# A change to a kernel

A Trainium2 kernel in raw Bass. Each change is traced through the code before it is run; then its result is given, and at the end why.

## The inputs

From the reference program:

~~~python
D_MODEL = 2048
BATCH = 1
SEQ = 256
DEPTH = 1
N_MIXERS = 4
MEM_LEN = 256
RMS_EPS = 1e-6
NEG = -1e30
BIG = 1e30
SSD_EXPAND = 2
SSD_D_INNER = SSD_EXPAND * D_MODEL
SSD_HEAD_DIM = 64
SSD_N_HEADS = SSD_D_INNER // SSD_HEAD_DIM
SSD_N_GROUPS = 8
SSD_HPG = SSD_N_HEADS // SSD_N_GROUPS
SSD_D_STATE = 128
SSD_CONV = 4
SSD_CHUNK = 128
SSD_CONV_DIM = SSD_D_INNER + 2 * SSD_N_GROUPS * SSD_D_STATE
SSD_IN_DIM = SSD_D_INNER + SSD_CONV_DIM + SSD_N_HEADS
NSA_HEAD_DIM = 128
NSA_N_HEADS = D_MODEL // NSA_HEAD_DIM
NSA_KV_GROUPS = 4
NSA_HPG = NSA_N_HEADS // NSA_KV_GROUPS
NSA_KV_DIM = NSA_KV_GROUPS * NSA_HEAD_DIM
NSA_CMP_BLOCK = 32
NSA_CMP_STRIDE = 16
NSA_CMP_HIDDEN = 256
NSA_SLC_BLOCK = 64
NSA_TOPK = 16
NSA_N_LOCAL = 2
NSA_WINDOW = 512
NSA_Q_BLOCK = 64
NSA_WIN_Q_BLOCK = 128
NSA_IN_DIM = NSA_N_HEADS * NSA_HEAD_DIM + 6 * NSA_KV_DIM + 3 * NSA_N_HEADS
SGU_CHUNK = 128
SGU_WIDTH = 2 * D_MODEL
SGU_GROUPS = 8
SGU_GROUP_DIM = SGU_WIDTH // SGU_GROUPS
XA_HEADS = 4
def setup_inputs(seed=0):
    out = dict(first_inputs(seed))
    for name, value in second_inputs(seed + 1).items():
        if name != "x":
            out[name + "_2"] = value
    return out
def setup_inputs(seed=0):
    import zlib
    import numpy as np
    out = dict(_drawn_inputs(seed))
    spreads = {}
    factors = {'ffn_conv_b': 3.42,
     'kv_norm_g_2': 8.0,
     'fgate_b_2': 64.0,
     'norm1_g_2': 5.354,
     'norm2_g_2': 8.0,
     'conv_b_2': 8.0,
     'final_g_2': 7.958}
    for name, (base, spread) in spreads.items():
        noise = np.random.default_rng([zlib.crc32(name.encode()), seed]).standard_normal(out[name].shape)
        drawn = base * np.exp(spread * noise) if base else spread * noise
        out[name] = __import__('jax').numpy.asarray(drawn.astype(out[name].dtype))
    for name, factor in factors.items():
        out[name] = (out[name] * factor).astype(out[name].dtype)
    return out
~~~

## The kernel

This version passes the check below. Parts that the changes do not touch are left out, as marked.

~~~python
from contextlib import ExitStack
import numpy as np
import concourse.bass as bass
from concourse import mybir
F32 = mybir.dt.float32
F32R = mybir.dt.float32r
ALU = mybir.AluOpType
ACT = mybir.ActivationFunctionType
AX_X = mybir.AxisListType.X
P = 128
L = 256
TT = L // P
D = 2048
KC = D // P
BLK = 512
# ... lines 16 to 19 left out
GROUPS, HPG, HD, NST = 8, 8, 64, 128
HEADS = GROUPS * HPG
# ... lines 22 to 43 left out
SCALE = float(P) ** -0.5
# ... lines 45 to 133 left out
class Chain:
    def __init__(self, eng, sem):
        self.eng, self.sem, self.n, self.reg, self.per = eng, sem, 0, None, 0
    def __call__(self, ins):
        self.n += 1
        ins.then_inc(self.sem, 1)
        self.eng.wait_ge(self.sem, self.n if self.reg is None else self.reg * self.per + self.n)
# ... lines 141 to 150 left out
def program(nc, I, out):
    with ExitStack() as ctx:
        def sb(name, shape, dt=F32):
            return ctx.enter_context(nc.sbuf_tensor(name, shape, dt))
        def sem(name):
            return ctx.enter_context(nc.semaphore(name))
# ... lines 157 to 189 left out
        xdt = x[:, 2048:3072].rearrange("p (a n) -> p a n", a=TT)
        yg = x[:, 3072:4096].rearrange("p (a n) -> p a n", a=TT)
# ... lines 192 to 194 left out
        bd = big[:, 10752:11264]
        yt = big[:, 7168:8192]
        x_rows = yt.rearrange("p (t r s k i) -> p t r s k i", t=TT, r=2, s=2, k=4)
# ... lines 198 to 204 left out
        dte = vb[:, 384:448]
# ... lines 206 to 209 left out
        dt_bias, a_log, d_skip = (small[:, k * HEADS:(k + 1) * HEADS] for k in range(3))
        acsT = big[0:HEADS, 6400:6656]
        ssd_diag = big[:, 6656:6912].rearrange("p (a t) -> p a t", a=TT)
        sp_tmp = [big[:, 5376 + 128 * k:5376 + 128 * (k + 1)] for k in range(8)]
        xa_kT = big[:, 4096:5120].rearrange(bank2, t=L)
        xa_v = big[:, 5120:6144].rearrange("p (a n) -> p a n", a=TT)
        xa_qT = big[:, 6144:7168].rearrange(bank2, t=L)
        xa_oT = big[:, 7168:8192].rearrange(bank2, t=L)
        prob = [u[:, 512 * k:512 * (k + 1)].rearrange("p (a s) -> p a s", a=TT) for k in range(2)]
        probT = [big[:, 8192 + 512 * h:8192 + 512 * (h + 1)] for h in range(XH)]
        mem_cols = [[big[:, 8192:9216], big[:, 9216:10240]], [big[:, 10240:11264], vb[:, 0:1024]]]
        aiqT = big[:, 0:2048].rearrange(bank2, t=L)
        a_vals = big[:, 0:2048].rearrange("p (a n) -> p a n", a=TT)
        bv = big[:, 0:2048].rearrange("p (a n) -> p a n", a=TT)
        w_uk = big[:, 2048:4096].rearrange("p (h r) -> p h r", h=AH)
        w_uv = big[:, 2048:4096].rearrange("p (h c d) -> p h c d", h=AH, c=2)
        bkT = big[:, 2048:4096].rearrange(bank2, t=L)
        a_keysT = big[:, 4096:6144].rearrange("p (h s) -> p h s", h=AH)
        skew = big[:, 6144:8192].rearrange("p (h s) -> p h s", h=AH)
        cum_rows = big[:, 6144:8192].rearrange("p (h s) -> p h s", h=BH)
        w_ukT = big[:, 8192:10240].rearrange("p (h c d) -> p h c d", h=AH, c=2)
        rl = [big[:, 8192 + 512 * k:8192 + 512 * k + P + L] for k in range(4)]
        mix_prob = [big[:, 8192 + 512 * k:8192 + 512 * (k + 1)].rearrange("p (a s) -> p a s", a=TT) for k in range(2)]
        mix_probT = [big[:, 9216 + 512 * (h % 2):9216 + 512 * (h % 2) + L + P] for h in range(AH)]
        mix_probT += [big[:, 4096 + 512 * h:4096 + 512 * h + L + P] for h in range(BH)]
        ckv = big[:, 10240:10752].rearrange("p (a r) -> p a r", a=TT)
        score = big[:, 10240:10752].rearrange("p (a s) -> p a s", a=TT)
        ckvT = big[:, 10752:11264].rearrange(bank2, t=L)
        aqT = x[:, 0:2048].rearrange(bank2, t=L)
        bqT = x[:, 2048:4096].rearrange(bank2, t=L)
        mixT = x[:, :].rearrange(bank2, t=L)
        odd = x[:, 0:2 * ODD].rearrange("p (a n) -> p a n", a=TT)
        aik2 = x[:, 768:1024].rearrange("p (a k n) -> p a k n", a=TT, k=2)
        onehot = x[0:NBUCKET, 1024:1536]
        line = x[0:AH, 1536:2048]
        kv_gain = x[:, 2048:2048 + RANK]
        table = x[0:NBUCKET, 2 * ODD:2 * ODD + AH]
        fg_bias = x[:, 2320:2320 + BH]
        fox_tmp = [x[:, 2400 + 16 * k:2416 + 16 * k] for k in range(8)]
        lf = x[:, 2560:2576].rearrange("p (a h) -> p a h", a=TT)
        mask = vb[:, 0:512].rearrange("p (a s) -> p a s", a=TT)
        aikT = vb[:, 512:768]
        head_bias = [big[:, 10752:10752 + P + L], vb[:, 512:512 + P + L]]
        iw = small[:, 128:160].rearrange("p (a h) -> p a h", a=TT)
        top8 = small[:, 160:176].rearrange("p (a k) -> p a k", a=TT)
        cumT = x[0:BH, 2816:3072]
        in2_diag = x[:, 3584:3840].rearrange("p (a t) -> p a t", a=TT)
        rstd_row = misc[:, :]
        rstd_diag = vb[:, 0:L].rearrange("p (a t) -> p a t", a=TT)
        gate_u, val_u = (u[:, s * 1024:(s + 1) * 1024].rearrange(bank2, t=L) for s in range(2))
        PB = [ctx.enter_context(nc.psum_tensor(f"PB{k}", [P, BLK], F32)) for k in range(4)]
        T = [ctx.enter_context(nc.psum_tensor(f"T{k}", [P, BLK], F32)) for k in range(4)]
        T2 = [t[:, :].rearrange(bank2, t=L) for t in T]
        acc = [PB, T]
        acsT_d = nc.dram_tensor("acsT_d", (HEADS, L), F32, kind="Internal").ap()
        x_d = nc.dram_tensor("x_d", (P, TT * D), F32, kind="Internal").ap()
        xs_d = nc.dram_tensor("xs_d", (P, 4 * L), F32, kind="Internal").ap()
        line_d = nc.dram_tensor("line_d", (AH, BLK), F32, kind="Internal").ap()
        cum_d = nc.dram_tensor("cum_d", (BH, L), F32, kind="Internal").ap()
        raw_landed = [sem(f"raw_landed{j}") for j in range(4)]
        c_landed = [sem(f"c_landed{j}") for j in range(4)]
        dt_landed = [sem(f"dt_landed{j}") for j in range(4)]
        odd_landed = [sem(f"odd_landed{j}") for j in range(4)]
        hi_ready, lo_ready = sem("hi_ready"), sem("lo_ready")
        quad_used = sem("quad_used")
        proj_evac = sem("proj_evac")
        tf = [sem(f"t{b}_full") for b in range(4)]
        te = [sem(f"t{b}_empty") for b in range(4)]
        xs_hi, xs_lo = sem("xs_hi"), sem("xs_lo")
        consts_ready, cols_ready = sem("consts_ready"), sem("cols_ready")
        rows0_landed, rows_landed = sem("rows0_landed"), sem("rows_landed")
        x_landed = [sem(f"x_landed{b}") for b in range(NB)]
        mem_landed = [sem(f"mem_landed{tt}") for tt in range(TT)]
        small_landed = sem("small_landed")
        sq_done, ms_done, rstd_done = sem("sq_done"), sem("ms_done"), sem("rstd_done")
        ph_full = [sem(f"ph{b}_full") for b in range(4)]
        ph_empty = [sem(f"ph{b}_empty") for b in range(4)]
        bank_done, bank_squared = sem("bank_done"), sem("bank_squared")
        h_hi_done = sem("h_hi_done")
        exp_asked, exp_done = sem("exp_asked"), sem("exp_done")
        da_ready, acsT_ready, acsT_stored = sem("da_ready"), sem("acsT_ready"), sem("acsT_stored")
        acs_landed, diff_made, diff_ready = sem("acs_landed"), sem("diff_made"), sem("diff_ready")
        decay_ready, m_ready = sem("decay_ready"), sem("m_ready")
        bc_tap, bc_ready, xs_tap, xc_ready = sem("bc_tap"), sem("bc_ready"), sem("xs_tap"), sem("xc_ready")
        bd_ready, yg_ready = sem("bd_ready"), sem("yg_ready")
        x_turned, x_stored, x_moved, xdt_ready = sem("x_turned"), [sem(f"x_stored{a}") for a in range(TT)], [sem(f"x_moved{a}") for a in range(TT)], sem("xdt_ready")
        y_turned, y_moved, yt_free = sem("y_turned"), sem("y_moved"), sem("yt_free")
        in2_low, in2_joined, in2_diag_ready = sem("in2_low"), [sem(f"in2_joined{a}") for a in range(2)], sem("in2_diag_ready")
        ssd_low, bc_joined, xs_joined = sem("ssd_low"), sem("bc_joined"), [sem(f"xs_joined{a}") for a in range(2)]
        bc_scaled, xs_scaled, bc_tapped, xs_tapped = sem("bc_scaled"), sem("xs_scaled"), sem("bc_tapped"), sem("xs_tapped")
        x_back, gain_landed, x_new, x_spilled = sem("x_back"), sem("gain_landed"), sem("x_new"), sem("x_spilled")
        gate_tap, val_tap, gate_act, ffn_mul = sem("gate_tap"), sem("val_tap"), sem("gate_act"), sem("ffn_mul")
        first_gate_full = sem("first_gate_full")
        diag_ready, row_full, row_taken = sem("diag_ready"), sem("row_full"), sem("row_taken")
        gate_bank_taken, up_ready, gate_tapped = sem("gate_bank_taken"), sem("up_ready"), sem("gate_tapped")
        low_copied = sem("low_copied")
        s_max, p_exp, p_ready = sem("s_max"), sem("p_exp"), sem("p_ready")
        m2_landed, m2_consts = sem("m2_landed"), sem("m2_consts")
        odd_ready = sem("odd_ready")
        turned, turn_taken = sem("turned"), sem("turn_taken")
        line_stored, skew_landed = sem("line_stored"), sem("skew_landed")
        uk_landed, uv_landed = sem("uk_landed"), sem("uv_landed")
        score_ready, bias_ready = sem("score_ready"), sem("bias_ready")
        cum_stored, cum_landed = sem("cum_stored"), sem("cum_landed")
        relu_used = sem("relu_used")
        out_ready, out_stored = sem("out_ready"), sem("out_stored")
        gained_early, scaled_out = sem("gained_early"), sem("scaled_out")
        dve_own, pool_own, pool_sums = sem("dve_own"), sem("pool_own"), sem("pool_sums")
        def quad(buf, j, n):
            return buf[:, j, :].rearrange("p (c n) -> p c n", c=4)[:, :, 0:n]
        def wide(buf, j):
            return buf[:, j, :].rearrange("p (c n) -> p c n", c=8)
        def y_tokens(a):
            return a.rearrange("p (a t i) -> p t a i", a=4, t=TT)
        def as_tokens(a):
            return a.rearrange("p (t a i) -> p t a i", a=4, t=TT)
        def t1_cb(g):
            return g * 2 + TB["ssd"][1]
        def t1_off(g, last=False):
            return g * 2 + (TB["ssd"][1] + (2 if last else 1))
        def col(name, k):
            return cols[:, bass.ds(k + COLS[name][0], 1)]
        def landed(unit):
            return 16 * (unit + 1 - (unit > U_ODD))
        def chunk(a, k):
            return a[:, bass.ds(k, 1), :].rearrange("p c t -> p (c t)")
        def keys(tt, causal=True):
            return P * (tt + 1) if causal else L
        def blocks(causal):
            return [(0, 0, 0), (0, 1, P), (1, 1, L)] if causal else [(0, 0, 0), (0, 1, P), (1, 0, L), (1, 1, L + P)]
        ragged = [slice(0, P), slice(P, P + L)]
        def sq_count(n, tt):
            return nth(n, tt) - TT * (n > N_Y)
        def group_at(tt, b):
            return (2 * b + tt) % 4, b // 2
        def xa_out_bank(h):
            b = (h + 2) % XH
            return b, (4, 4, 2, 2)[b]
        def xa_full(engine, b, use):
            engine.wait_ge(tf[b], TB["xa"][b] + use + 1)
        def xa_taken(engine, b, use):
            engine.wait_ge(te[b], TB["xa"][b] + use + 1)
        def h_bank(n, tt, b):
            if tt == 0 and n in BY_TILE:
                at = FIRST_TILE_BANK[b]
                return PB[at], ph_full[at], ph_empty[at], BY_TILE.index(n)
            if n in BY_GROUP:
                at, use = group_at(tt, b)
                return T[at], tf[at], te[at], TB[n][at] + use
            return T[b], tf[b], te[b], TB[n][b] + (tt if n not in BY_TILE else 0)
        def t_idx(n):
            return TRANSPOSED.index(n)
        def split_count(n, tt, b):
            if n in BY_GROUP:
                return 8 * t_idx(n) + 2 * b + tt + 1
            at = FIRST_TILE_ORDER.index(b) if tt == 0 and n in BY_TILE else b
            return 8 * t_idx(n) + 4 * tt + at + 1
        def in2_full(engine, name, i):
            b, n = IN2_USE[name, i]
            engine.wait_ge(tf[b], TB["in2"][b] + n + 1)
        def in2_taken(engine, name, i):
            b, n = IN2_USE[name, i]
            engine.wait_ge(te[b], TB["in2"][b] + n + 1)
        def staged(k):
            return u[:, (k % 2) * 1024:(k % 2 + 1) * 1024].rearrange(bank2, t=L)
        def in2_bank(name, i):
            return IN2_USE[name, i][0]
        def turns(k):
            return 2 * sum(t <= k for t in TURNED)
# ... lines 379 to 490 left out
        def _(pool):
# ... lines 492 to 500 left out
            for dst, name in ((dt_bias, "ssd_dt_bias"), (a_log, "ssd_a_log"), (d_skip, "ssd_d")):
                pool.dma_start(dst, I[name][0].partition_broadcast(P)).then_inc(small_landed, 16)
# ... lines 503 to 509 left out
            def branch_root(post, scale=None):
# ... lines 511 to 514 left out
                if scale is not None:
# ... lines 516 to 521 left out
                if scale is not None:
# ... lines 523 to 605 left out
            for dst, src in ((onehot, I["bucket_onehot"]), (table, I["t5_table_2"]),
                             (kv_gain, I["kv_norm_g_2"][0].partition_broadcast(P)),
                             (fg_bias, I["fgate_b_2"][0].partition_broadcast(P))):
                pool.dma_start(dst, src).then_inc(m2_landed, 16)
# ... lines 610 to 657 left out
        def _(act):
            def hi(q, land, j, n=4 * BLK, land_sem=None, first=False):
# ... lines 660 to 662 left out
                dst, src = (w_hi[:, j, :], raw[:, j, :]) if n == 4 * BLK else (quad(w_hi, j, n), quad(raw, j, n))
                nc.scalar.activation(dst, src, ACT.Copy).then_inc(hi_ready, 1)
# ... lines 665 to 670 left out
            def evac(q, pair, dst, norm, n=BLK, func=ACT.Copy, c0=0):
                act.wait_ge(rstd_done, nth(norm, TT - 1))
                act.wait_ge(quad_used, q + 4)
                for tt in range(TT):
                    ins = nc.scalar.activation(dst[:, tt, 0:n], PB[2 * pair + tt][:, c0:c0 + n], func, scale=rstd(norm)[:, tt:tt + 1])
# ... lines 676 to 678 left out
            def h_hi(n, tt, gain, k0, quads=None, banks=range(4)):
                for b in banks:
                    if quads is not None:
# ... lines 682 to 714 left out
            def square_bank(n, tt, nb, src, scratch, each=None):
# ... lines 716 to 719 left out
                elif each is not None:
# ... lines 721 to 729 left out
            def after_down(unit, post, n, k, gain, k0, scratch=xn_big):
                if post is not None:
# ... lines 732 to 735 left out
                if post is not None:
# ... lines 737 to 739 left out
                if post is not None:
# ... lines 741 to 783 left out
            def half_low(q, pair, dst):
                act.wait_ge(quad_used, q)
                for f in range(2):
                    ins = nc.scalar.activation(dst[:, f, :], PB[2 * pair + f][:, L:2 * L], ACT.Copy)
                ins.then_inc(ssd_low, 1)
            def group(g, prev, nxt):
# ... lines 790 to 800 left out
                else:
# ... lines 802 to 813 left out
                    nc.scalar.activation(dte, dte, ACT.Exp).then_inc(exp_done, 1)
# ... lines 815 to 923 left out
            def ffn(n, norm, down_name):
# ... lines 925 to 927 left out
                def conv(i, dst, src, c0, tap):
                    for k in range(4):
                        c = i * 4 + k
                        ins = nc.scalar.activation(dst(c, k), src(k), ACT.Identity, bias=col(cb, c + c0),
                                                   scale=col(cw, c + (c0 + (FFN_TAPS - 1) * 2 * FC)))
                    ins.then_inc(tap, 1)
                def low_out(q, banks, dst):
                    act.wait_ge(quad_used, q + 4)
                    for f in range(4):
                        ins = nc.scalar.activation(dst[:, f, :], banks[f][:, L:2 * L], ACT.Copy)
# ... lines 938 to 1012 left out
            def in2_copy(name, i, dst, src, func=ACT.Copy, scale=1.0):
                in2_full(act, name, i)
                nc.scalar.activation(dst, src, func, scale=scale).then_inc(te[in2_bank(name, i)], 1)
# ... lines 1016 to 1070 left out
        def _(pe):
# ... lines 1072 to 1074 left out
            def up(q, pair, n, evac_before, after=None, norm=None, inside={}, entry=False):
# ... lines 1076 to 1090 left out
                by_tile = norm is not None and norm[0] in BY_TILE
# ... lines 1092 to 1094 left out
                by_quad = norm is not None and norm[0] in BY_GROUP
                if evac_before is not None:
# ... lines 1097 to 1104 left out
                for j in range(4):
# ... lines 1106 to 1113 left out
                    if norm is not None:
# ... lines 1115 to 1123 left out
            def down(name, plan, then=None):
                unit, xi, n, _ = DOWN[name]
                def tile(j, tt, first, last, banks=range(NB)):
                    h, l = (t[:, j, tt * P:(tt + 1) * P] for t in (hT_hi, hT_lo))
                    for a, w in ((h, w_hi), (h, w_lo), (l, w_hi)):
                        for nb in banks:
                            ins = nc.tensor.matmul(acc[tt][nb][:, :], a, w[:, j, nb * BLK:(nb + 1) * BLK],
                                                   start=(first and j == 0 and a is h and w is w_hi),
                                                   stop=(last and j == 3 and a is l))
# ... lines 1133 to 1173 left out
                def turn_first(at):
                    if then is not None and at in FIRST_TILE_AT:
# ... lines 1176 to 1308 left out
            def off_diagonal(g, last=False):
                pe.wait_ge(bd_ready, g + 1)
                bank_free(1, t1_off(g, last))
                nc.tensor.matmul(T[1][:, :], cb_off, bd, start=True, stop=True).then_inc(tf[1], 1)
            def diagonal(g):
                pe.wait_ge(m_ready, g + 1)
                pe.wait_ge(xdt_ready, g + 1)
                for c in range(TT):
                    bank_free(2 + c, g + tb[2 + c])
                    for h in range(HPG):
                        for r in range(2):
                            rows_ = slice(r * HD, (r + 1) * HD)
                            ins = nc.tensor.matmul(T[2 + c][rows_, h * HD:(h + 1) * HD], ssd_m[:, h, c * P + r * HD:c * P + (r + 1) * HD],
                                                   xdt[:, c, h * HD:(h + 1) * HD], start=True, stop=True)
# ... lines 1323 to 1326 left out
            def turn_last_y():
                pe.wait_ge(yg_ready, GROUPS)
                turn_block(2, [tb[2 + b] + GROUPS for b in range(2)], yg)
# ... lines 1330 to 1413 left out
            def up_turned(q, banks, free, after={}, uses=None):
                for j in range(4):
                    wh, wl = quad(w_hi, j, BLK), quad(w_lo, j, BLK)
                    pe.wait_ge(lo_ready, q + j + 1)
                    for c in range(4):
                        k = 4 * j + c
                        both = hT[:, k, :, :].rearrange("p a t -> p (a t)")
                        for f in range(4):
# ... lines 1422 to 1425 left out
                            if uses is not None and k == KC - 1:
# ... lines 1427 to 1608 left out
        def _(dve):
# ... lines 1610 to 1612 left out
            def signal(semaphore):
                k = next(marks)
                V.memset(idle[:, k:k + 1], 0.0).then_inc(semaphore, 1)
            def lo(q, j, n=4 * BLK):
                dve.wait_ge(hi_ready, q + j + 1)
                dst, src, h = (w_lo[:, j, :], raw[:, j, :], w_hi[:, j, :]) if n == 4 * BLK else \
                    (quad(w_lo, j, n), quad(raw, j, n), quad(w_hi, j, n))
                V.tensor_tensor(dst, src, h.bitcast(F32), ALU.subtract).then_inc(lo_ready, 1)
# ... lines 1621 to 1671 left out
            def branch_mean(post, tt, scale):
                s1 = ssq(post)[:, tt:tt + 1]
                bank_sums(post, tt)
                if scale is not None:
# ... lines 1676 to 1689 left out
            def branch_added(post, tt, scale, marks, third=None):
                r1 = rstd(post)[:, tt:tt + 1]
                dve.wait_ge(rstd_done, nth(post, tt))
                if scale is not None and tt == 0:
                    own(V.tensor_tensor(r1, r1, scale[:, tt:tt + 1], ALU.mult))
                for nb in range(NB):
# ... lines 1696 to 1698 left out
                    if third is not None and nb == 2:
                        third()
            def product_added(tt, k, unit, src, third=None):
                for nb in range(NB):
# ... lines 1703 to 1705 left out
                    if third is not None and nb == 2:
                        third()
            def after_down(unit, k, post, scale, n, gain, k0):
                def scaled(tt, banks):
                    return [] if post is None else branch_scaled(post, tt, k, banks)
                def added(tt, marks, third=None):
                    if post is None:
# ... lines 1713 to 1715 left out
                marks = scaled(0, range(NB))
                if post is not None:
# ... lines 1718 to 1721 left out
                marks = scaled(1, (0,))
                lo_unit(unit, js=(2,))
                h_lo(n, 0, gain, k0, FIRST_TILE_ORDER[1:2])
                marks += scaled(1, (1, 2, 3))
# ... lines 1726 to 1747 left out
            def tap(dst, src, shift, w):
                return V.scalar_tensor_tensor(dst[:, shift:L], src[:, 0:L - shift], w, dst[:, shift:L], ALU.mult, ALU.add)
# ... lines 1750 to 1752 left out
            signal(cols_ready)
# ... lines 1754 to 1757 left out
            def other_cols():
# ... lines 1759 to 1765 left out
                dve.wait_ge(te[1], TB["params"][1] + 1)
                signal(cols_ready)
            def time_steps():
                dve.wait_ge(proj_evac, E_DT)
                dve.wait_ge(small_landed, 48)
                own(V.memset(yssq[:, 0, :], 0.0))
                dve.wait_ge(rstd_done, nth(N_X, TT - 1))
                for tt in range(TT):
                    V.tensor_scalar(ssd_diag[:, tt, :], ident[:, :], rstd(N_X)[:, tt:tt + 1], None, ALU.mult)
                t0 = sp_tmp[0].rearrange("p (a h) -> p a h", a=TT)
                own(V.tensor_tensor(t0, t0, dt_bias.unsqueeze(1).broadcast_to([P, TT, HEADS]), ALU.add))
                softplus(sp_tmp, 2)
                own(V.tensor_copy(vb[:, 0:128], sp_tmp[0]))
                V.scalar_tensor_tensor(da, dt, -1.0, a_log.unsqueeze(1).broadcast_to([P, TT, HEADS]), ALU.mult, ALU.mult)\
                    .then_inc(da_ready, 1)
            def sums():
                dve.wait_ge(tf[2], TB["dt"][2] + 1)
                own(V.tensor_copy(vb[:, 256:384], T[2][:, 0:128]))
                own(V.tensor_copy(rstd_row, T[2][:, L:2 * L]))
                own(V.tensor_tensor(dte, T[2][:, 128:192], acs[:, 0, :], ALU.subtract))
                signal(te[2])
                signal(exp_asked)
                dve.wait_ge(tf[3], TB["dt"][3] + 1)
                own(V.tensor_copy(acsT, T[3][0:HEADS, 0:L]))
                signal(te[3])
                signal(acsT_ready)
                dve.wait_ge(exp_done, 4)
            tb = TB["ssd"]
            def by_head(a, g, n=HPG):
                return a[:, bass.ds(g * HPG, HPG)].unsqueeze(2).broadcast_to([P, HPG, HD])
            heads = lambda a: a.rearrange("p (h d) -> p h d", d=HD)
            def half_joined(n, pair, dst, joined_):
                dve.wait_ge(ssd_low, n)
                for f in range(2):
                    ins = V.tensor_tensor(dst[:, f, :], PB[2 * pair + f][:, 0:L], dst[:, f, :], ALU.add)
                ins.then_inc(joined_, 1)
            def bc_out(g):
                half_joined(g * 3, 0, u_bc, bc_joined)
                dve.wait_ge(bc_joined, g)
                V.tensor_tensor(u_bc, u_bc, rstd_row.unsqueeze(1).broadcast_to([P, 2, L]), ALU.mult).then_inc(bc_scaled, 1)
            def xs_out(g):
                half_joined(g * 3 + 2, 0, u_xs[:, 2:4, :], xs_joined[1])
                for a in range(2):
                    dve.wait_ge(xs_joined[a], g + 1)
                V.tensor_tensor(u_xs, u_xs, rstd_row.unsqueeze(1).broadcast_to([P, 4, L]), ALU.mult).then_inc(xs_scaled, 1)
            def bc_taps(g, prev):
                dve.wait_ge(bc_tap, g + 1)
                for t in range(SSD_TAPS - 2, -1, -1):
                    for k in range(2):
                        ins = tap(bc[:, k, :], u_bc[:, k, :] if prev else T2[0][:, k, :], SSD_TAPS - 1 - t,
                                  col("ssd_conv_w", g + (32 + 8 * k + t * CONV_CH)))
                    if t:
                        own(ins)
                ins.then_inc(bc_tapped if prev else te[0], 1)
            def xs_taps(g):
                dve.wait_ge(xs_tap, g + 1)
                for t in range(SSD_TAPS - 2, -1, -1):
                    for k in range(4):
                        ins = tap(xc[:, k, :], u_xs[:, k, :], SSD_TAPS - 1 - t, col("ssd_conv_w", g * 4 + (k + t * CONV_CH)))
                    if t:
                        own(ins)
                ins.then_inc(xs_tapped, 1)
            def cb_out(g):
                dve.wait_ge(tf[1], t1_cb(g) + 1)
                V.tensor_tensor(cbm, T2[1][:, :, 0:P], triu[:, :].unsqueeze(1).broadcast_to([P, TT, P]), ALU.mult)
                V.tensor_copy(cb_off, T[1][:, P:2 * P]).then_inc(te[1], 1)
            def decayed(g):
                dve.wait_ge(te[1], t1_cb(g) + 1)
                dve.wait_ge(decay_ready, g + 1)
                for c in range(TT):
                    m = ssd_m[:, :, c * P:(c + 1) * P]
                    ins = V.tensor_tensor(m, m, cbm[:, c, :].unsqueeze(1).broadcast_to([P, HPG, P]), ALU.mult)
                ins.then_inc(m_ready, 1)
            def turn_x(g):
                dve.wait_ge(xc_ready, g + 1)
                for k in range(4):
                    ins = V.transpose(xct[:, k], xc[:, k, :].rearrange("p (t i) -> p t i", i=32))
                ins.then_inc(x_turned, 1)
            def by_pair(a, g, r):
                return a[:, bass.ds(g * HPG, HPG)].rearrange("p (k r) -> p k r", r=2)[:, :, r].unsqueeze(2).broadcast_to([P, 4, 32])
# ... lines 1846 to 1861 stand in the diff
                    dve.wait_ge(tf[tt], use + 1)
                    V.tensor_tensor(heads(xdt[:, tt, :]), heads(T[tt][:, :]), by_head(dt[:, tt, :], g), ALU.mult)
                    V.tensor_tensor(heads(yg[:, tt, :]), heads(T[tt][:, :]), by_head(d_skip, g), ALU.mult).then_inc(te[tt], 1)
                    dve.wait_ge(te[tt], use + 1)
                    if tt == 0:
                        V.tensor_tensor(heads(bd), heads(xdt[:, 0, :]), by_head(dte, g), ALU.mult).then_inc(bd_ready, 1)
                signal(xdt_ready)
            def gather(g, last=False):
                for c in range(TT):
                    dve.wait_ge(tf[2 + c], g + (tb[2 + c] + 1))
                    V.tensor_tensor(yg[:, c, :], T[2 + c][:, :], yg[:, c, :], ALU.add).then_inc(te[2 + c], 1)
                dve.wait_ge(proj_evac, g + E_Z)
                dve.wait_ge(te[2], g + (tb[2] + 1))
                V.tensor_tensor(yg[:, 0, :], yg[:, 0, :], zs[:, 0, :], ALU.mult)
                dve.wait_ge(tf[1], t1_off(g, last) + 1)
                V.tensor_tensor(heads(bd), heads(T[1][:, :]), by_head(eacs, g), ALU.mult).then_inc(te[1], 1)
                dve.wait_ge(te[1], t1_off(g, last) + 1)
                dve.wait_ge(te[3], g + (tb[3] + 1))
                own(V.tensor_tensor(yg[:, 1, :], yg[:, 1, :], bd, ALU.add))
                V.tensor_tensor(yg[:, 1, :], yg[:, 1, :], zs[:, 1, :], ALU.mult).then_inc(yg_ready, 1)
            def squared(g):
                dve.wait_ge(yg_ready, g + 1)
                for c in range(TT):
                    own(V.tensor_tensor_reduce(bd, yg[:, c, :], yg[:, c, :], 1.0, 0.0, ALU.mult, ALU.add,
                                               accum_out=yssq[:, 1, c:c + 1]))
                own(V.tensor_tensor(yssq[:, 0, :], yssq[:, 0, :], yssq[:, 1, :], ALU.add))
            def turn_y(g):
                dve.wait_ge(yt_free, g + 1)
                out = yt.rearrange("p (b t i) -> p t b i", b=16, t=TT)
                for tt in range(TT):
                    ins = V.transpose(out[:, tt], yg[:, tt, :].rearrange("p (b i) -> p b i", i=32))
                ins.then_inc(y_turned, 1)
                dve.wait_ge(y_turned, g + 1)
            def group(g, prev, nxt):
                q = g * 12 + 4 * U_SSD
                def lo_next(j):
                    if nxt:
                        lo(q + 12, j, 2 * NST)
                    else:
                        lo(4 * U_WOUT, j)
                for j in range(4):
                    lo(q + 4, j)
                    if not prev:
                        if j == 0:
                            means(N_X, D)
                        if j == 2:
                            other_cols()
                            time_steps()
                if prev:
                    bc_out(g)
                    xs_back(g - 1)
                lo(q + 8, 0)
                if prev:
                    gather(g - 1)
                half_joined(g * 3 + 1, 1, u_xs[:, 0:2, :], xs_joined[0])
                if prev:
                    squared(g - 1)
                    turn_y(g - 1)
                else:
                    sums()
                lo(q + 8, 1)
                bc_taps(g, prev)
                lo(q + 8, 2)
                lo(q + 8, 3)
                xs_out(g)
                cb_out(g)
                lo_next(0)
                xs_taps(g)
                if not nxt:
                    wout_first()
                lo_next(1)
                if nxt:
                    turn_x(g)
                lo_next(2)
                if nxt:
                    decayed(g)
                lo_next(3)
            group(0, False, True)
            with V.Fori(0, GROUPS - 2) as i:
                own.enter(i, 9)
                group(i + 1, True, True)
            own.leave(GROUPS - 2)
            group(GROUPS - 1, True, False)
            last_xs_back()
            decayed(GROUPS - 1)
            gather(GROUPS - 1, True)
            squared(GROUPS - 1)
            own(V.tensor_copy(ssq(N_Y), yssq[:, 0, :]))
            for tt in range(TT):
                mean(N_Y, tt, DI)
            wout_rest()
# ... lines 1953 to 1963 left out
            def xa_turned(use, dst, scale):
                for b in range(2):
                    xa_full(dve, b, use)
                    V.tensor_scalar(dst[:, 2 * b:2 * b + 2, :], T2[b], scale, None, ALU.mult).then_inc(te[b], 1)
# ... lines 1968 to 2012 left out
            def ffn(n, norm, down_name):
# ... lines 2014 to 2024 left out
                def scaled(dst):
                    V.tensor_tensor(dst, dst, rstd_row.unsqueeze(1).broadcast_to([P, 4, L]), ALU.mult).then_inc(up_ready, 1)
# ... lines 2027 to 2044 left out
                def joined(u_n, banks, dst, taken):
                    dve.wait_ge(low_copied, u_n)
                    for f in range(4):
                        ins = V.tensor_tensor(dst[:, f, :], banks[f][:, 0:L], dst[:, f, :], ALU.add)
                        ins.then_inc(taken(f), 1)
                def pair(i, first=False, last=False):
# ... lines 2051 to 2055 left out
                    else:
                        joined(i * 2 + u0, PB, gate_u, lambda f: gate_bank_taken)
                        dve.wait_ge(gate_bank_taken, i * 4 + 4 * ((n - 1) * (FB - 1)))
                        scaled(gate_u)
# ... lines 2060 to 2071 left out
                    scaled(val_u)
# ... lines 2073 to 2085 left out
            factor = {"aq": SCALE, "bq": SCALE}
            def unit_out(k):
# ... lines 2088 to 2092 left out
                if k in HALVES:
                    for a in range(2):
                        dve.wait_ge(in2_joined[a], k - HALVES[0] + 1)
                        c = 4 * half_ + 2 * a
                        V.scalar_tensor_tensor(dest[kind][:, c:c + 2, :], staged(k)[:, 2 * a:2 * a + 2, :], factor.get(kind, 1.0),
                                               rstd_row.unsqueeze(1).broadcast_to([P, 2, L]), ALU.mult, ALU.mult).then_inc(turn_taken, 1)
                    return
                for b in range(2):
                    dve.wait_ge(turned, 1 + b)
                    c = 4 * half_ + 2 * b
                    V.tensor_scalar(dest[kind][:, c:c + 2, :], PB[2 * (k % 2) + b][:, :].rearrange(bank2, t=L), factor.get(kind, 1.0),
# ... lines 2104 to 2293 left out
~~~

## The check

Each version is built for the chip and then run in the instruction-level simulator with its race detector on. The run must end, and the outputs must be finite and agree with the reference within bounds. A version can fail by a data race, a semaphore race, a deadlock, NaN or inf, wrong values, a read of memory that it has not written, or a refusal by the build. The simulator fills memory that was never written with NaN and refuses most reads of bytes that still belong to an earlier tile.

## Change 1, to the kernel above

~~~diff
--- before.py
+++ after.py
@@ -1846,16 +1846,20 @@
             def in_heads(a, r, s):
                 return a.rearrange("p (k r s i) -> p r s k i", k=4, r=2, s=2)[:, r, s]
             def xs_back(g):
+                def scaled(dst, tt, factor):
+                    for r in range(2):
+                        for s in range(2):
+                            ins = V.tensor_tensor(in_heads(dst[:, tt, :], r, s), x_rows[:, tt, r, s], by_pair(factor, g, r), ALU.mult)
+                    return ins
                 for tt in range(TT):
                     dve.wait_ge(x_moved[tt], g * 64 + 64)
-                    for dst, factor in ((xdt, dt[:, tt, :]), (yg, d_skip)):
-                        for r in range(2):
-                            for s in range(2):
-                                ins = V.tensor_tensor(in_heads(dst[:, tt, :], r, s), x_rows[:, tt, r, s], by_pair(factor, g, r), ALU.mult)
-                        if dst is xdt and tt == 0:
-                            own(ins)
-                            V.tensor_tensor(heads(bd), heads(xdt[:, 0, :]), by_head(dte, g), ALU.mult).then_inc(bd_ready, 1)
+                    ins = scaled(xdt, tt, dt[:, tt, :])
+                    if tt == 0:
+                        own(ins)
+                        V.tensor_tensor(heads(bd), heads(xdt[:, 0, :]), by_head(dte, g), ALU.mult).then_inc(bd_ready, 1)
                 ins.then_inc(xdt_ready, 1)
+                for tt in range(TT):
+                    scaled(yg, tt, d_skip)
             def last_xs_back():
                 g = GROUPS - 1
                 for tt, use in enumerate((tb[0] + 1, t1_cb(g) + 1)):
~~~

### Trace

**Step 1. The diff.**
- Hunk 1a adds a local helper `scaled(dst, tt, factor)`. It issues four `V.tensor_tensor` multiplies (r and s in 0..1) from `x_rows[:, tt, r, s]` into `dst[:, tt, :]` and returns the last.
- Hunk 1b: the first `tt` loop now waits `x_moved[tt]` and writes only `xdt`. At `tt == 0` it then does `own(ins)` and the `bd` product with `bd_ready`.
- Hunk 1c: `ins.then_inc(xdt_ready, 1)` now sits on the last `xdt` multiply instead of the last `yg` multiply.
- Hunk 1d: a second `tt` loop writes `yg` from `x_rows` and `d_skip`, after the increment and with no increment of its own.
- Buffers: `x_rows` (a view of `yt`, `big[:, 7168:8192]`), `xdt` (`x[:, 2048:3072]`), `yg` (`x[:, 3072:4096]`), `bd`. Semaphores: `x_moved`, `own`, `bd_ready`, `xdt_ready`.

**Step 2. Helper values and operand legality.** Is the arithmetic the same? Before, the pair list was `(xdt, dt[:, tt, :])` and `(yg, d_skip)`. The calls pass exactly these. `by_pair(factor, g, r)` closes over the same g. The `ins` inside `scaled` is local and returned, so the outer `ins = scaled(...)` names the r=1, s=1 multiply. All operands are the same SBUF views on the same engine. No legality question arises.

**Step 3. Increment counts.** For g=0, tt=0: four xdt multiplies, `own(ins)` on the fourth, then bd with `bd_ready`. For tt=1: four multiplies, and the outer `ins` is the fourth of these. It takes `xdt_ready` once. The bd product is not assigned to `ins`, so no instruction carries two increments. One `own`, one `bd_ready` and one `xdt_ready` per call are the former counts. `own.enter(i, 9)` therefore still holds in the loop (g=0..5 from inside it) and in the last group (g=6). g=7 goes through the untouched `last_xs_back`. Values `g + 1` in `pe.wait_ge(xdt_ready, g + 1)` and `pe.wait_ge(bd_ready, g + 1)` are still met, so no deadlock comes from counts.

**Step 4. Does `xdt_ready` still cover what PE reads?** `diagonal(g)` reads `xdt[:, c, ...]` for c=0 and 1. The increment is on the last of the eight xdt multiplies. Vector work finishes in queue order (the Trainium skill calls the ScalarE, VectorE and GpSimdE queues strict FIFO, and says engine-attached increments fire on completion). The kernel relied on the same thing before, with one increment after sixteen multiplies. The xdt read is covered. `off_diagonal` reads `bd` behind `bd_ready`, which is attached to the bd write itself. Both close.

**Step 5. x_rows and yt.** The yg multiplies read both halves of `yt` after the waits on `x_moved[0]` and `x_moved[1]`, which are both behind them in the first loop. The data has landed. The next writer of `yt` on this engine is `turn_y(g)`, later in the queue, after `gather` and `squared`, which wait `yg_ready`. That increment follows the yg multiplies in queue order, so the reads are over. The next DMA refill follows `turn_x` of the group after, which is later still. No early overwrite.

**Step 6. yg overwritten too early?** The former readers of `yg` are the transposes in `turn_y(g-1)`, closed by `dve.wait_ge(y_turned, g + 1)` in that function. The write is safe against old readers.

**Step 7. Who orders the yg writes before `gather` reads them?** In `group(g, True, ...)` the Vector order is `bc_out(g)`, `xs_back(g - 1)`, `lo(q + 8, 0)`, `gather(g - 1)`. `gather` begins with `dve.wait_ge(tf[2 + c], g + (tb[2 + c] + 1))` and then `V.tensor_tensor(yg[:, c, :], T[2 + c][:, :], yg[:, c, :], ALU.add)`. It reads the bytes just written by the second loop and writes them back.

Before the change the chain was: last yg multiply completes, `xdt_ready`, PE passes `pe.wait_ge(xdt_ready, g + 1)`, the diagonal matmuls raise `tf[2 + c]`, and the add starts. That wait proved all eight yg writes done. Now `xdt_ready` fires before any yg multiply, so `tf[2]` proves only the xdt writes and bd.

**Step 8. Does same-engine order replace it?** The Trainium skill states that the DRAIN does not make a same-engine read-after-write safe, and that Bass same-engine dependencies often need a wait. It also says one intervening Vector op removes the measured stale read on silicon; `lo(q + 8, 0)` is such an op. The check, however, is a race detector. The kernel waits even across intervening operations: `decayed` waits `te[1]` for `cbm` with many taps in between, and `squared` waits `yg_ready` although `half_joined` stands between. The intervening `lo` cannot be taken as the ordering edge by itself.

**Step 9. Is there another edge?** `lo(q + 8, 0)` waits `hi_ready`, an ACT increment which does not name the yg writes. It raises `lo_ready` to q + 9 on completion, after the yg multiplies. If PE consumed that value before the matmuls raising `tf[2]`, the wait in `gather` would cover yg after all. The printed part of `diagonal` waits only `m_ready`, `xdt_ready` and the banks. `m_ready` for g-1 was raised in the previous group. The bank waits refer to earlier `te` uses. The PE program that places `diagonal(g - 1)` relative to the `q + 8` quads is left out. In the printed lines no edge exists.

**Step 10. Trip by hand.** g=1: `xs_back(0)` raises `xdt_ready` to 1 after xdt tt=1. Eight yg multiplies follow, then `lo(20 + 4*U_SSD, 0)`. PE may run `diagonal(0)` as soon as `xdt_ready` is 1 and raise `tf[2]` while yg is being written. `gather(0)` then passes its wait with nothing awaited that the yg writes raised. The middle trip g=4 with `xs_back(3)` and the last, g=7 with `xs_back(6)`, are alike. `gather(7)` follows `last_xs_back`, whose yg writes carry `te[tt]` and are awaited. The detector looks at missing ordering, so a favourable timing does not save the pair.

**Step 11. Weighing.** Counts, values, xdt, bd and yt hold. The remaining fault is the read of `yg` in `gather` after un-awaited writes in the second loop of `xs_back`, first met in group 1. Values would probably come out right, since the queue is in order and `lo` intervenes, so a data race report is the expected failure. The main doubt is whether the omitted PE order takes `lo_ready` of the q + 8 quad before `diagonal`. The forecast is a data race on `yg`.

Verdict before the run: it fails with a data race (chance of passing: 27 in 100).

### Result

The version failed with a data race.

~~~text
RaceCondition: Single-core race (core 0)
READ(x) without proper synchronization with prior op WRITE(x) which is DVE instruction #133, but this READ is only synchronized with DVE instructions through #132.
Prior Instruction I-10429 : DVE TensorTensor out=[dt.float32@x_set+3072:[[4096, 128], [128, 4], [1, 32]]] in=[dt.float32@big_set+7168:[[11264, 128], [1, 128]], dt.float32@small_set:R[DVE_tmp_10434][[192, 128], [2, 4], [0, 32]]] op=AluOpType.mult 
Current Instruction I-10456 : DVE TensorTensor wait:S[t2_full]>=R[DVE_tmp_10453] out=[dt.float32@x_set+3072:[[4096, 128], [1, 512]]] in=[dt.float32@T2_set:[[512, 128], [1, 512]], dt.float32@x_set+3072:[[4096, 128], [1, 512]]] op=AluOpType.add  update:S[t2_empty]++1
~~~

## Trying a fix

Step 7 found this fault. WRITE #133 is the first `yg` multiply of the new second loop (`x_set+3072`), directly after the last `xdt` multiply, #132, which raises `xdt_ready`. I-10456 is the `gather` add for `c == 0`; its `t2_full` wait proves DVE work only through #132.

~~~diff
--- before.py
+++ after.py
@@ -1860,5 +1860,6 @@
                 ins.then_inc(xdt_ready, 1)
                 for tt in range(TT):
-                    scaled(yg, tt, d_skip)
+                    ins = scaled(yg, tt, d_skip)
+                own(ins)
             def last_xs_back():
                 g = GROUPS - 1
@@ -1943,5 +1944,5 @@
             group(0, False, True)
             with V.Fori(0, GROUPS - 2) as i:
-                own.enter(i, 9)
+                own.enter(i, 10)
                 group(i + 1, True, True)
             own.leave(GROUPS - 2)
~~~

`own` on the last `yg` multiply makes Vector wait for all eight before `gather`, while `xdt_ready` stays early. A looped group had nine `own` calls: one in `xs_back`, one in `gather`, three in `squared`, two each in `bc_taps` and `xs_taps`; now ten, matching `own.enter(i, 10)`. The risks are the left-out `enter` and `leave` arithmetic, likely generic in `per`, and a left-out user of `xdt_ready` that relied on `yg`. Both look small. Chance of passing: 88 in 100.

The patched version passed the check.

The run confirms that waiting on the last `yg` multiply closes the race, and that `own.enter(i, 10)` fits the left-out counter code; the patched version was not run on a chip. The patch supplies the missing semaphore edge and keeps the early `xdt_ready`. Its wait stands earlier than the order requires: Vector waits inside `xs_back`, before `lo(q + 8, 0)`, though the first reader of `yg` is `gather`. The printed lines show no other place to mend: `last_xs_back` already awaits its `yg` writes through `te[tt]`.

## Why change 1 failed

The deciding rule behind the checker's message: a Vector read needs a wait or an explicit drain that covers the earlier Vector write of the same bytes, and queue order alone does not count. Before the change PE carried that edge: `xdt_ready` followed all the `yg` multiplies, and the diagonal matmuls that raise `tf[2 + c]` waited for it.

On a chip, not run: the Trainium skill's measurements show one intervening Vector op removing the stale read. Here `lo(q + 8, 0)` intervenes, so likely only the checker objects, though that is a measurement and not a guarantee.

The trace in hindsight. Steps 7 and 9 decided it, and both hold. The recounted numbers hold as well: sixteen multiplies stood before `xdt_ready` at first, eight after the change, and `lo_ready` reaches q + 9.

Step 5 is false in "`gather` and `squared`, which wait `yg_ready`": `gather` raises `yg_ready`, and of the two `squared` alone waits for it. The ordering conclusion there survives through `squared`. Its remark on the DMA refill, and the PE placement in step 9, rested on left-out lines.

The message settles the doubts of steps 8 and 9: neither the left-out PE order nor the intervening `lo` supplies the edge. The patched version passed, so the check found no second fault behind the first.

To carry over. When a semaphore increment is moved earlier past writes, list every later access that was ordered with those writes only through that semaphore, including accesses on the same Vector queue reached by way of another engine.
